# A change to a kernel

A Trainium2 kernel in Tile. Each change is traced through the code before it is run; then its result is given, and at the end why.

## The inputs

From the reference program:

~~~python
D_MODEL = 1024
BATCH = 1
SEQ = 512
DEPTH = 2
CTX_LEN = 256
GRID_W = 64
RWKV_HEADS = 8
RWKV_HEAD_DIM = 64
RWKV_W = RWKV_HEADS * RWKV_HEAD_DIM
DECAY_LORA = 64
ICLR_LORA = 64
GATE_LORA = 128
RWKV_COLS = 3 * RWKV_W + DECAY_LORA + ICLR_LORA + GATE_LORA
N_DIR = 2
DIFF_HEADS = 8
DIFF_HEAD_DIM = 32
DIFF_V_DIM = 2 * DIFF_HEAD_DIM
DIFF_QK = DIFF_HEADS * 2 * DIFF_HEAD_DIM
DIFF_W = DIFF_HEADS * DIFF_V_DIM
DIFF_COLS = 2 * DIFF_QK + DIFF_W
IN_COLS = RWKV_COLS + DIFF_COLS
MIX_W = RWKV_W + DIFF_W
D_FF = 4 * D_MODEL
Q_BLOCK = 128
ROPE_BASE = 10000.0
NORM_EPS = 1e-6
LNX_EPS = 64e-5
SUBLN_EPS = 1e-5
kernel_name = "hybrid_rwkv7_diffattn_dit"
_drawn_inputs = setup_inputs
def setup_inputs(seed: int = 0) -> dict:
    key = jax.random.key(seed)
    ks = jax.random.split(key, 32)
    f32 = jnp.float32
    D = D_MODEL
    nrm = lambda k, shape, s: jax.random.normal(k, shape, f32) * s
    return {
        "x": nrm(ks[0], (BATCH, SEQ, D), 1.0),
        "c": nrm(ks[1], (BATCH, D), 1.0),
        "ctx": nrm(ks[2], (BATCH, CTX_LEN, D), 1.0),
        "c_ctx": nrm(ks[3], (D,), 1.0),
        "ada_w": nrm(ks[4], (DEPTH, D, 6 * D), 0.5 * D ** -0.5),
        "ada_b": nrm(ks[5], (DEPTH, 6 * D), 0.02),
        "g_pre_mix": 1.0 + nrm(ks[6], (DEPTH, D), 0.02),
        "g_post_mix": 1.0 + nrm(ks[7], (DEPTH, D), 0.02),
        "g_pre_mlp": 1.0 + nrm(ks[8], (DEPTH, D), 0.02),
        "g_post_mlp": 1.0 + nrm(ks[9], (DEPTH, D), 0.02),
        "w_in": nrm(ks[10], (DEPTH, D, IN_COLS), D ** -0.5),
        "shift_mu": jax.random.uniform(ks[11], (DEPTH, RWKV_COLS), f32),
        "k_k": 0.85 + nrm(ks[12], (DEPTH, RWKV_W), 0.02),
        "k_a": 1.0 + nrm(ks[13], (DEPTH, RWKV_W), 0.02),
        "w0": jax.random.uniform(ks[14], (DEPTH, N_DIR, RWKV_W), f32, -3.0, 0.0),
        "w_b": nrm(ks[15], (DEPTH, N_DIR, DECAY_LORA, RWKV_W), 0.1),
        "a0": nrm(ks[16], (DEPTH, N_DIR, RWKV_W), 0.1),
        "a_b": nrm(ks[17], (DEPTH, N_DIR, ICLR_LORA, RWKV_W), 0.1),
        "g_b": nrm(ks[18], (DEPTH, GATE_LORA, RWKV_W), GATE_LORA ** -0.5),
        "r_k": nrm(ks[19], (DEPTH, RWKV_HEADS, RWKV_HEAD_DIM), 0.1),
        "lnx_g": 1.0 + nrm(ks[20], (DEPTH, RWKV_W), 0.02),
        "lnx_b": nrm(ks[21], (DEPTH, RWKV_W), 0.02),
        "lam_q1": nrm(ks[22], (DEPTH, DIFF_HEAD_DIM), 0.1),
        "lam_k1": nrm(ks[23], (DEPTH, DIFF_HEAD_DIM), 0.1),
        "lam_q2": nrm(ks[24], (DEPTH, DIFF_HEAD_DIM), 0.1),
        "lam_k2": nrm(ks[25], (DEPTH, DIFF_HEAD_DIM), 0.1),
        "subln_g": 1.0 + nrm(ks[26], (DEPTH, DIFF_V_DIM), 0.02),
        "w_out": nrm(ks[27], (DEPTH, MIX_W, D), MIX_W ** -0.5),
        "w_ff1": nrm(ks[28], (DEPTH, D, D_FF), D ** -0.5),
        "w_ff2": nrm(ks[29], (DEPTH, D_FF, D), D_FF ** -0.5),
    }
def setup_inputs(seed=0):
    import zlib
    import numpy as np
    out = dict(_drawn_inputs(seed))
    spreads = {}
    factors = {'g_pre_mix': 5.218,
     'g_post_mix': 6.535,
     'g_pre_mlp': 6.364,
     'g_post_mlp': 6.776,
     'k_k': 64.0,
     'k_a': 37.324,
     'a0': 5.614,
     'lnx_g': 64.0,
     'lnx_b': 64.0,
     'lam_q1': 8.0,
     'lam_k1': 8.0,
     'lam_q2': 46.644,
     'lam_k2': 23.642,
     'subln_g': 61.444}
    for name, (base, spread) in spreads.items():
        noise = np.random.default_rng([zlib.crc32(name.encode()), seed]).standard_normal(out[name].shape)
        drawn = base * np.exp(spread * noise) if base else spread * noise
        out[name] = jnp.asarray(drawn.astype(out[name].dtype))
    for name, factor in factors.items():
        out[name] = (out[name] * factor).astype(out[name].dtype)
    return out
~~~

## The kernel

This version passes the check below. Parts that the changes do not touch are left out, as marked.

~~~python
import math
from contextlib import ExitStack
from itertools import islice
import numpy as np
import concourse.bass as bass
import concourse.tile as tile
from concourse import mybir
F32 = mybir.dt.float32
F32R = mybir.dt.float32r
AF = mybir.ActivationFunctionType
ALU = mybir.AluOpType
AX = mybir.AxisListType
PSUM = bass.MemoryType.PSUM
DRAM = bass.MemoryType.DRAM
L = 2
D = 1024
T = 768
# ... lines 18 to 24 left out
POFF = {}
# ... lines 26 to 31 left out
DOFF = {}
# ... lines 33 to 44 left out
def shape_consts():
# ... lines 46 to 54 left out
    sr, tr = np.where(low, s, rev(s)), np.where(left, rev(t), t)
# ... lines 56 to 70 left out
def host_layout(inputs):
    g = {k: np.ascontiguousarray(v) for k, v in inputs.items()}
    A = {}
# ... lines 74 to 91 left out
    P = np.zeros((L, 128, NPC), np.float32)
# ... lines 93 to 114 left out
    def add(self, g):
        self.q.append(g)
# ... lines 117 to 135 left out
class K:
    def __init__(self, tc, I, out, dbg=None, stop=None):
        self.tc, self.nc, self.I, self.out = tc, tc.nc, I, out
# ... lines 139 to 141 left out
    def n(self, s):
        self.uid += 1
        return f"{s}_{self.uid}"
    def pool(self, es, name, bufs, space=None, side=None):
# ... lines 146 to 148 left out
        return es.enter_context(self.tc.tile_pool(name=self.n(name), bufs=bufs, reuse_waits="tile", **kw))
    def run(self):
        with ExitStack() as es:
# ... lines 152 to 155 left out
            self.dr = es.enter_context(self.tc.tile_pool(name="dr", bufs=1, space=DRAM))
# ... lines 157 to 161 left out
    def setup(self):
        nc, I = self.nc, self.I
# ... lines 164 to 168 left out
        self.ident, self.bones, self.hsel, self.mf, self.mb = (C(k) for k, _ in CCOLS)
        self.pw1 = self.cp.tile([128, 1], F32, name="pw")
# ... lines 171 to 174 left out
        nc.scalar.activation(th, cc, AF.Tanh, scale=0.5)
        nc.vector.tensor_scalar(th, th, 0.5, 0.5, ALU.mult, ALU.add)
        self.sc = self.cp.tile([128, 8, 32], F32, name="sc")
        nc.gpsimd.memset(self.sc, 0.0)
        nc.vector.tensor_tensor(self.sc[:, :, 0:2], cc, th, ALU.mult)
        self.pc, self.dc, self.nlam, self.mods = [], [], [], {}
        for l in range(L):
# ... lines 182 to 187 left out
            P, Q = (lambda k: p[:, slice(*POFF[k])]), (lambda k: d[:, slice(*DOFF[k])])
# ... lines 189 to 210 left out
    def Q(self, l, k):
        return self.dc[l][:, slice(*DOFF[k])]
# ... lines 213 to 217 left out
    def ada_half(self, l, ch, hf, ps, tag):
        nc = self.nc
        acc = ps.tile([128, 128], F32, name=self.n("adar"), tag=tag, bufs=1 if tag == "a" else 2)
        for kp in range(4):
            raw = self.raw(self.I["ada_w"][l, ch, hf, kp // 2][:, 2 * (kp % 2):2 * (kp % 2) + 2], [128, 2, 512])
            for k in range(2):
                for g in range(4):
                    nc.tensor.matmul(acc[32 * g:32 * g + 32, :], self.sc[:, 2 * kp + k, :],
                                     raw[:, k, g * 128:g * 128 + 128], start=(kp + k == 0), stop=(kp == 3 and k == 1),
                                     skip_group_check=True)
# ... lines 228 to 230 left out
    def ada_cols(self, l, kind, ps, tag="m"):
# ... lines 232 to 237 left out
        for hf in range(2):
            sl = slice(4 * hf, 4 * hf + 4)
            for s in range(2):
# ... lines 241 to 244 left out
                pt = ps.tile([128, 128], F32, name=self.n("adat"), tag=tag, bufs=1 if tag == "a" else 2)
# ... lines 246 to 256 left out
    def ada_rows(self, l, kind, ps, tag="m"):
# ... lines 258 to 271 left out
    def rstd(self, ss, n, eps, cols):
        nc = self.nc
        m = self.sm.tile([128, cols], F32, name=self.n("ms"), tag="ms")
        nc.vector.tensor_scalar(m, ss, 1.0 / n, eps, ALU.mult, ALU.add)
        r = self.sm.tile([128, cols], F32, name=self.n("rs"), tag="rs")
        nc.gpsimd.tensor_tensor(r, m, self.pw1.to_broadcast([128, cols]), ALU.pow)
        return r
# ... lines 279 to 284 left out
    def split_w(self, src, shape, raws=None, pool=None, tiles=None):
# ... lines 286 to 288 left out
        for i, raw in enumerate(raws or self.halves(src, shape)):
# ... lines 290 to 293 left out
    def mm3(self, out, pairs, step=8, start=True):
# ... lines 295 to 297 left out
        for i, (sh, sl, mh, ml) in enumerate(pairs):
            for j, (a, b) in enumerate(((sh, mh), (sh, ml), (sl, mh))):
                nc.tensor.matmul(out, a, b, start=(start and i == 0 and j == 0),
                                 stop=(i == n - 1 and j == 2), skip_group_check=not start)
# ... lines 302 to 304 left out
    def now(self, gen):
        for _ in gen:
            pass
    def new_hT(self):
        t = {}
        for g in (1, 0):
            for f in "hl":
                t[f, g] = self.hpool.tile([128, 4, T], F32R, name=self.n("h" + f), tag=f"h{f}{g}")
        self.hTg = t
        return [[t[f, k // 4][:, k % 4] for k in range(8)] for f in "hl"]
    def norm(self, x, xn, junk):
        nc = self.nc
        junk = junk()
        ss = self.sm.tile([128, 1], F32, name=self.n("ss"), tag="ss")
        nc.scalar.activation(junk, x, AF.Square, accum_out=ss)
        r = self.rstd(ss, 1024.0, 1e-6, 1)
        nc.vector.tensor_scalar(xn, x, r, None, ALU.mult)
    def norm_T(self, xn, group, mods, hT, pool, ps, toks):
# ... lines 323 to 327 left out
        for kt in range(8):
            pt = ps()
            for j in range(2):
                nc.tensor.transpose(pt[:, j], xn[j][:, kt * 128:kt * 128 + 128], self.ident)
            a, b = Am[:, kt, group:group + 1], Bm[:, kt, group:group + 1]
            h = cut(hh[kt])
            f = pool.tile([128, 2, 128], F32, name=self.n("hf"), tag="hf", bufs=3)
            if kt % 2:
                nc.scalar.activation(f, pt, AF.Identity, scale=a, bias=b)
                nc.gpsimd.tensor_copy(h, f)
            else:
                nc.scalar.activation(h, pt, AF.Identity, scale=a, bias=b)
                nc.vector.tensor_scalar(f, pt, a, b, ALU.mult, ALU.add)
            o = (nc.gpsimd if kt % 2 else nc.vector).tensor_tensor(cut(hl[kt]), f, h.bitcast(F32), ALU.subtract)
        self.normed = o.ins
    def layer(self, l):
        nc, I = self.nc, self.I
        last = l == L - 1
        if l == 0:
# ... lines 347 to 351 left out
            with ExitStack() as es:
# ... lines 353 to 357 left out
                xT = np_.tile([128, 8, T], F32, name="xT", bufs=1)
                gen = self.ada_cols(0, "mix", ps)
                next(gen)
                for i in range(6):
                    x = xp.tile([128, 1024], F32, name=self.n("x"), tag="x")
                    nc.scalar.dma_start(x, self.xsrc[i])
                    junk = np_.tile([128, 1024], F32, name=self.n("junk"), tag="junk", bufs=3)
                    ss = self.sm.tile([128, 1], F32, name=self.n("ss"), tag="ss")
                    nc.scalar.activation(junk, x, AF.Square, accum_out=ss)
                    r = self.rstd(ss, 1024.0, 1e-6, 1)
                    nc.vector.tensor_scalar(junk, x, r, None, ALU.mult)
                    for hf in range(2):
                        pt = ps.tile([128, 4, 128], F32, name=self.n("pt"), tag="pt")
                        for k in range(4):
                            kt = hf * 4 + k
                            nc.tensor.transpose(pt[:, k, :], junk[:, kt * 128:kt * 128 + 128], self.ident)
                        dst = xT[:, hf * 4:hf * 4 + 4, i * 128:i * 128 + 128]
                        if hf == 0:
                            nc.scalar.copy(dst, pt)
                        else:
                            nc.vector.tensor_copy(dst, pt)
                Am, Bm = self.mods[(0, "mix")]
                for q in gen:
                    if q is None:
                        continue
                    for kt in range(4 * q, 4 * q + 4):
                        f = np_.tile([128, T], F32, name=self.n("hf"), tag="hf", bufs=2)
                        for g, sl in ((1, slice(0, 256)), (0, slice(256, 768))):
                            a, b = Am[:, kt, g:g + 1], Bm[:, kt, g:g + 1]
                            nc.scalar.activation(hh[kt][:, sl], xT[:, kt, sl], AF.Identity, scale=a, bias=b)
# ... lines 388 to 390 left out
        if "dhT" in self.dbg and l == self.dbg.get("layer", 0):
            with ExitStack() as es:
                dp = self.pool(es, "dbgp", 2)
                for kt in range(8):
                    f = dp.tile([128, T], F32, name=self.n("df"), tag="df")
                    nc.vector.tensor_tensor(f, self.hT[0][kt].bitcast(F32), self.hT[1][kt].bitcast(F32), ALU.add)
                    nc.sync.dma_start(self.dbg["hT"][kt], f)
        if self.phase_wr(l, last):
# ... lines 399 to 403 left out
        self.phase_o(l, last)
        if self.stop == f"{l}o":
            return
        self.phase_f(l, last)
        if last:
            self.hes.close()
    def phase_wr(self, l, last):
        nc, tc, I = self.nc, self.tc, self.I
        hh, hl = self.hT
        dr = self.dr
        self.zd = dr.tile([17, 128, T], F32, name=f"zd{l}")
        zpos = lambda j: ZI(j // 4, j % 4) if j < 8 else j + 4
        self.gd = dr.tile([4, 128, T], F32, name=f"gd{l}")
        self.vnd = dr.tile([T, 512], F32, name=f"vnd{l}")
        self.od = dr.tile([8, 128, T], F32, name=f"od{l}")
        qd = [[dr.tile([128, T], F32, name=f"qd{l}_{j}_{s}") for s in range(2)] for j in range(8)]
        LAT, CTX, ALL = slice(256, 768), slice(0, 256), slice(0, 768)
        i0 = 2 if last else 0
        esl, esr, esp = ExitStack(), ExitStack(), ExitStack()
        wpw = [self.pool(esl, "wp", 1) for _ in range(2)]
# ... lines 424 to 429 left out
        ep = self.pool(esr, "ep", 2, side="right")
        p1 = self.pool(esr, "p1", 2, PSUM, side="right")
        psc = self.pool(esr, "psc", 2, PSUM, side="right")
        vn = vp.tile([128, 6, 512], F32, name=self.n("vn"))
# ... lines 434 to 443 left out
        def flush():
            while pend:
                pend.pop(0)()
# ... lines 447 to 456 left out
        def big(pairs, n):
            step = 6 if n == 512 else 12
            def products(ps):
                yield from ((1.3 for _ in self.mm3(ps, pairs, step)))
# ... lines 461 to 467 left out
        def run_posts(limit):
            k = 0
            while k < len(posts) and limit > 0:
                if posts[k][0] <= clock[0]:
                    yield from posts.pop(k)[1]()
# ... lines 473 to 475 left out
        def qk_post(j, raw, wc):
            def rot(ps):
                nc.tensor.matmul(ps, perm, raw[:, LAT], start=True, stop=True)
            def evac(ps):
# ... lines 480 to 482 left out
                def split():
                    nc.vector.tensor_tensor(raw[:, LAT], raw[:, LAT], t2, ALU.add)
                    rg = ALL if wc else LAT
                    h = zp.tile([128, T], F32, name=self.n("qh"), tag="zs")
                    lo = zp.tile([128, T], F32, name=self.n("ql"), tag="zr")
# ... lines 488 to 494 left out
        def qk_evac(j, sl, wc, box):
            def evac(ps):
                if not box:
                    box.append(zp.tile([128, T], F32, name=self.n("qraw"), tag="qraw"))
                nc.scalar.activation(box[0][:, sl], ps, AF.Copy, scale=32.0 ** -0.5 if j < 4 else 1.0)
# ... lines 500 to 502 left out
        def sums_post(q, sq, sl):
            def mm(ps):
                nc.tensor.matmul(ps, self.hsel[:, q * 8:q * 8 + 8], sq[:, sl], start=True, stop=True)
            def evac(ps):
                if q == 0 and sl is CTX:
                    sums.append(z1p.tile([8, T], F32, name=self.n("ssum"), tag="ssum"))
# ... lines 509 to 516 left out
        def rnorm_post():
            def mm(ps):
                for i in range(6):
                    nc.tensor.transpose(ps[:, i, :], sums[0][:, i * 128:i * 128 + 128], self.ident[0:8, 0:8])
            def evac(ps):
                rn = self.sm.tile([128, 48], F32, name=self.n("rn"), tag="rn", bufs=1)
                nc.vector.tensor_scalar(rn, ps.rearrange("p a b -> p (a b)"), 1e-24, None, ALU.max)
                nc.gpsimd.tensor_tensor(rn, rn, self.pw1.to_broadcast([128, 48]), ALU.pow)
# ... lines 525 to 530 left out
        def kk_post(q, g, r6, box):
            n3 = 4 if g == 0 else 2
            sl = slice(g * 512, g * 512 + n3 * 128)
            def mm(ps):
                if g == 0:
                    ex = zp.tile([128, 6, 2, 64], F32, name=self.n("ex"), tag="zs")
                    nc.vector.tensor_copy(ex, r6[:, :, 2 * q:2 * q + 2].unsqueeze(3).to_broadcast([128, 6, 2, 64]))
                    kr = zp.tile([128, T], F32, name=self.n("kr"), tag="qraw")
                    nc.sync.dma_start(kr, self.zd[ZI(1, q)])
                    box.extend([ex.rearrange("p i h c -> p (i h c)"), kr])
                for i in range(n3):
                    ti = g * 4 + i
                    nc.tensor.transpose(ps[:, i * 128:i * 128 + 128], box[0][:, ti * 128:ti * 128 + 128], self.ident)
# ... lines 544 to 549 left out
        def vt_post(q, g, zr, box):
            n3 = 4 if g == 0 else 2
            def mm(ps):
                if g == 0:
                    box.append(zp.tile([128, T], F32, name=self.n("vs"), tag="qraw"))
                for i in range(n3):
                    ti = g * 4 + i
                    nc.tensor.transpose(ps[:, i * 128:i * 128 + 128], zr[:, ti * 128:ti * 128 + 128], self.ident)
            def evac(ps):
                vs = box[0]
                nc.scalar.copy(vs[:, g * 512:g * 512 + n3 * 128], ps)
# ... lines 561 to 565 left out
        def gate_post(q, sl, zr, box, rg):
            def mm(ps):
                if sl is LAT:
                    box.append(zp.tile([128, T], F32, name=self.n("gs"), tag="qraw"))
                nc.tensor.matmul(ps, gb[:, q * 128:q * 128 + 128], zr[:, sl], start=True, stop=True)
            def evac(ps):
                nc.scalar.copy(box[0][:, sl], ps)
                if sl is CTX or last:
                    nc.sync.dma_start(self.gd[q, :, rg], box[0][:, rg])
            return lambda: unit([128, sl.stop - sl.start], small(mm, 0.9 if sl is LAT else 0.45), evac)
        def rw_evac(j, sl, wc, box):
            z = zpad
            mu1, muh = self.Q(l, "mu1")[:, j:j + 1], self.Q(l, "muh")[:, j:j + 1]
            o = 1 if sl is CTX else 3
            def evac(ps):
                if not box:
                    box.extend([zp.tile([128, T], F32, name=self.n("zr"), tag="zr"),
                                zp.tile([128, T], F32, name=self.n("zs"), tag="zs")])
                zr, s = box
                a, b = sl.start + o, sl.stop + o
                nc.scalar.copy(z[:, a:b], ps)
                nc.scalar.activation(zr[:, sl], ps, AF.Identity, scale=mu1)
# ... lines 588 to 590 left out
            def finish():
# ... lines 592 to 599 left out
                if 4 <= j < 8:
                    sq = zp.tile([128, T], F32, name=self.n("sq"), tag="zs")
                    nc.scalar.activation(sq, zr, AF.Square, scale=self.P(l, "kk")[:, j - 4:j - 3])
                    for x in (CTX, LAT):
                        posts.append((now, sums_post(j - 4, sq, x)))
# ... lines 605 to 608 left out
                if j == 13:
                    nc.scalar.activation(zr[:, rg], zr[:, rg], AF.Tanh, scale=0.5)
                    nc.vector.tensor_scalar(zr[:, rg], zr[:, rg], 0.5, 0.5, ALU.mult, ALU.add)
                    for q in range(4):
                        b2 = []
                        for x in ((LAT,) if last else (LAT, CTX)):
                            posts.append((now, gate_post(q, x, zr, b2, rg)))
            return evac
        def stream(order):
            loads = (r for p in order for r in self.halves(I["w_in"][l, p], [128, 8, 256]))
            ring = [next(loads) for _ in range(3)]
            def feed():
                for _ in range(2):
                    yield ring.pop(0)
                    ring.extend(islice(loads, 1))
            w = self.split_w(None, [128, 8, 256], feed(), wpw[0])
            for n, p in enumerate(order):
                wh, wl = w
                nxt = lambda: self.split_w(None, [128, 8, 256], feed(), wpw[(n + 1) % 2])
                if p >= 11:
# ... lines 629 to 631 left out
                    elif order[n - 1:n + 1] == [11, 12]:
# ... lines 633 to 636 left out
                    for i, b in turns:
# ... lines 638 to 644 left out
                        yield from unit([128, 256], big([(hh[k][:, tk], hl[k][:, tk], wb[0][:, k, :], wb[1][:, k, :])
                                                         for k in range(8)], 256),
                                        lambda ps, i=i, cs=cs: nc.scalar.copy(vn[:, i, cs], ps))
# ... lines 648 to 650 left out
                else:
                    for c in range(2):
                        cs = slice(c * 128, c * 128 + 128)
                        box = []
                        if p >= 7:
                            j = (p - 7) * 2 + c
                            wc = not (last and p < 9)
                            ev = qk_evac
                        else:
                            j = p * 2 + c
                            wc = not (last and (j < 4 or j == 13))
                            ev = rw_evac
                        for sl in (CTX, LAT) if wc else (LAT,):
                            m = sl.stop - sl.start
                            yield from unit([128, m], big([(wh[:, k, cs], wl[:, k, cs], hh[k][:, sl], hl[k][:, sl])
                                                           for k in range(8)], m), ev(j, sl, wc, box))
                            if c == 0 and sl is LAT and n + 1 < len(order):
                                w = self.split_w(None, [128, 8, 256], feed(), wpw[(n + 1) % 2])
                        clock[0] += 1
                        yield from run_posts(3)
                ended.add(p)
            while posts or pend:
                flush()
                clock[0] += 1
                yield from run_posts(100)
        def stacks(h):
            j, o = h // 2, (h % 2) * 64
            qs = st.tile([128, 2, T], F32R, name=self.n("qs"), tag="qs")
            ks = st.tile([128, 2, T], F32R, name=self.n("ks"), tag="ks")
            rg = LAT if last else ALL
            for b in range(4):
                nc.gpsimd.dma_start(qs[32 * b:32 * b + 32, :, rg],
                                    qd[j][b // 2][o:o + 64, rg].rearrange("(h p) t -> p h t", p=32))
                nc.gpsimd.dma_start(ks[32 * b:32 * b + 32, :, :],
                                    qd[4 + j][b % 2][o:o + 64, :].rearrange("(h p) t -> p h t", p=32))
            return qs, ks
        def stA(h, i, qs, ks):
# ... lines 688 to 694 stand in the diff
                    k1 = min(k0 + 512, nk * 128)
                    nc.tensor.matmul(sc[:, k0:k1], qs[:, br, tk], ks[:, br, k0:k1], start=True, stop=True)
                nm = self.sm.tile([128, 1], F32, name=self.n("nm"), tag="nm")
                nc.vector.tensor_reduce(nm, sc, AX.X, ALU.max, negate=True)
                ee = ep.tile([128, nk * 128], F32, name=self.n("e"), tag=f"e{br}")
                nc.scalar.activation(ee, sc, AF.Exp, bias=nm, accum_out=ls[:, br:br + 1])
                e.append(ee)
# ... lines 702 to 713 stand in the diff
                for k in range(k0, k1):
                    nc.tensor.transpose(pt[:, (k - k0) * 128:(k - k0) * 128 + 128],
                                        e[0][:, k * 128:k * 128 + 128], self.ident)
                if k0 == 0:
# ... lines 718 to 757 stand in the diff
        proj.until(lambda: all(("qk", j) in ended for j in (0, 1, 4, 5)))
        side = Fill()
        R = None
        items = [(h, i) for h in range(8) for i in range(i0, 6)]
        per = FILLS[l]
        sk = {0: stacks(0)}
        sa, sb, sn = [], [], Fill()
        for n in range(len(items) + 2):
            f = lambda: (proj(per) if proj.q else side(1))
            if not proj.q and esl is not None:
                esl.close()
                self.hes.close()
                esl = None
                if self.stop != f"{l}w":
                    R = self.recurrence(l, last, esp, side)
            if n < len(items):
                h, i = items[n]
                if i == i0 and h + 1 < 8:
                    if h == 3:
                        proj.until(lambda: 12 in ended)
                        proj.until(lambda: all(("qk", j) in ended for j in (2, 3, 6, 7)))
# ... lines 779 to 799 stand in the diff
            esl.close()
            self.hes.close()
            if self.stop != f"{l}w":
                R = self.recurrence(l, last, esp, side)
        if l == self.dbg.get("layer", 0):
            if "z" in self.dbg:
                for j in range(13):
                    nc.sync.dma_start(self.dbg["z"][j], self.zd[zpos(j)])
                for j in range(4):
                    nc.sync.dma_start(self.dbg["kk"][j], self.zd[ZI(2, j)])
                    nc.sync.dma_start(self.dbg["gate"][j], self.gd[j])
                    nc.sync.dma_start(self.dbg["odT"][j], self.od[4 + j])
                nc.sync.dma_start(self.dbg["vn"], self.vnd)
        esr.close()
        if R is None:
            return True
        R()
        esp.close()
        return False
    def recurrence(self, l, last, es, side):
        nc, tc, I, dr = self.nc, self.tc, self.I, self.dr
        tp = self.pool(es, "tp", 1)
        iv = self.pool(es, "iv", 1)
        pwp = self.pool(es, "prepw", 1)
        setp = [self.pool(es, "sets", 1) for _ in range(4)]
        one = self.pool(es, "one", 1)
        pms = [self.pool(es, "pmr", 1, PSUM) for _ in range(2)]
        def bank(shape):
            p = pms.pop(0)
            pms.append(p)
            return p.tile(shape, F32, name=self.n("pb"), tag="m")
        late = {}
        wab = pwp.tile([128, 2, 512], F32, name=self.n("wab"))
        nc.sync.dma_start(wab, I["wab"][l].rearrange("d p c -> p d c"))
        ltz = [tp.tile([128, 2, 128], F32, name=self.n("ltz")) for _ in range(2)]
# ... lines 835 to 841 left out
        sc = [one.tile([128, 4, 64], F32, name=self.n("sc")) for _ in range(2)]
# ... lines 843 to 847 left out
        def prep_a(n, d, pp):
            need_y = not (last and n < 2)
# ... lines 850 to 855 left out
            ld = tp.tile([128, 6, 128], F32, name=self.n("ld"), tag="ld", bufs=3)
# ... lines 857 to 859 left out
            for p in range(2):
                cs = slice((pp + p) * 128, (pp + p) * 128 + 128)
                nc.tensor.matmul(pw[:, p, :, :], wab[:, d, cs], lt, start=True, stop=True, skip_group_check=True)
            th = tp.tile([128, 2, 128], F32, name=self.n("th"), tag="th", bufs=2)
            ta = tp.tile([128, 2, 128], F32, name=self.n("ta"), tag="ta", bufs=2)
            q = d * 4 + pp
            for p in range(2):
                nc.scalar.activation(th[:, p, :], pw[:, p, 0, :], AF.Tanh, scale=0.5,
                                     bias=self.Q(l, "w0h")[:, q + p:q + p + 1])
            for p in range(2):
                nc.scalar.activation(ta[:, p, :], pw[:, p, 1, :], AF.Tanh, scale=0.5,
                                     bias=self.Q(l, "a0h")[:, q + p:q + p + 1])
            return ld, th, ta
        def prep_b(n, d, pp, ld, th, ta):
            need_y = not (last and n < 2)
            if pp == 0:
# ... lines 876 to 879 left out
                dcv = one.tile([128, 8], F32, name=self.n("dc"), tag=f"dc{d}", bufs=3)
# ... lines 881 to 892 left out
            sg = tp.tile([128, 4, 65], F32, name=self.n("sg"), tag="sg", bufs=2)
            nc.gpsimd.memset(sg[:, :, 0:1] if d == 0 else sg[:, :, 64:65], 0.0)
            nc.gpsimd.tensor_scalar(sg[:, :, off:off + 64], v4(th), 0.5, 0.5, ALU.mult, ALU.add)
            cs = tp.tile([128, 4, 65], F32, name=self.n("cs"), tag="cs", bufs=2)
# ... lines 897 to 901 left out
            ex = tp.tile([128, 4, 65], F32, name=self.n("ex"), tag="ex", bufs=2)
            nc.scalar.activation(ex, cs, AF.Exp, scale=-EM)
            xi = tp.tile([128, 4, 65], F32, name=self.n("xi"), tag="sg", bufs=2)[:, :, 0:64]
            nc.scalar.activation(xi, cs[:, :, off:off + 64], AF.Exp, scale=EM, bias=self.lh)
            yield
            m1 = th
            for p in range(2):
                nc.scalar.activation(m1[:, p, :], ta[:, p, :], AF.Identity, scale=self.P(l, "ka")[:, pp + p:pp + p + 1],
                                     bias=self.Q(l, "kac")[:, pp + p:pp + p + 1])
            nc.vector.tensor_tensor(m1, m1, k, ALU.mult)
            nc.vector.scalar_tensor_tensor(ta, ta, 1.0, kk, ALU.add, ALU.mult)
            BK = tp.tile([128, 4, 128], F32, name=self.n("BK"), tag="BK", bufs=2)
# ... lines 914 to 920 left out
            for hf in range(2):
                hs = slice(hf * 64, hf * 64 + 64)
                pgt = bank([128, 4, 128])
                for u in range(4):
                    nc.tensor.matmul(pgt[:, u, 0:nn], BK[hs, u, :], KR[hs, 2 * pp + u, 0:nn],
                                     start=True, stop=True, skip_group_check=True)
                nc.vector.tensor_tensor(G[:, us, hf, 0:nn], pgt[:, :, 0:nn],
                                        msk[:, 0:nn].unsqueeze(1).to_broadcast([128, 4, nn]), ALU.mult)
            yield
            pt = bank([128, 512])
            for u in range(4):
                nc.tensor.transpose(pt[:, u * 128:u * 128 + 128], BK[:, u, :], self.ident)
            nc.scalar.copy(BN[:, us, :].rearrange("p u t -> p (u t)"), pt)
# ... lines 934 to 936 left out
        def preps():
            todo = [(n, d, pp) for n in range(6) for d in range(2) for pp in (0, 2)]
            nxt = prep_a(*todo[0])
            for i, it in enumerate(todo):
# ... lines 941 to 964 left out
        def eliminate(N, W, n):
            for t in range(1, 31):
# ... lines 967 to 970 left out
                ve.tensor_tensor(prv, W[:, 0:k, t:t + 1].to_broadcast([128, k, w]),
                                        N[:, t:t + 1, t + 1:32].to_broadcast([128, k, w]), ALU.mult)
# ... lines 973 to 977 left out
        def inv(n):
            N = iv.tile([128, 32, 32], F32, name=self.n("N"), tag="N", bufs=2)
            W = iv.tile([128, 16, 32], F32, name=self.n("W"), tag="W", bufs=2)
# ... lines 981 to 993 left out
            nc.scalar.copy(R, W.rearrange("p s t -> p t s"))
# ... lines 995 to 998 left out
            TT = iv.tile([64, 16, 32], F32, name=self.n("TT"), tag="TT")
# ... lines 1000 to 1011 left out
        def merge(n):
            TT = tts.pop(n)
# ... lines 1014 to 1017 left out
            Z = iv.tile([64, 16, 32], F32, name=self.n("Z"), tag="Z")
            for u in range(16):
                nc.tensor.matmul(zps[e, u, :], Gs[0][a, u, 32:64], TT[a, u, :],
                                 start=True, stop=True, skip_group_check=True)
                nc.tensor.matmul(zps[a, u, :], Gs[1][e, u, 0:32], TT[e, u, :],
                                 start=True, stop=True, skip_group_check=True)
            nc.scalar.copy(Z.rearrange("p u (i r) -> p u r i", r=2), zps.rearrange("p u (r i) -> p u r i", r=2))
            nps = get([64, 16, 32])
            for u in range(16):
                nc.tensor.matmul(nps[a, u, :], Z[e, u, :], Gs[0][e, u, 32:64],
                                 start=True, stop=True, skip_group_check=True)
                nc.tensor.matmul(nps[e, u, :], Z[a, u, :], Gs[1][a, u, 0:32],
                                 start=True, stop=True, skip_group_check=True)
            nc.vector.tensor_copy(Gs[0][a, :, 32:64], nps[a])
            nc.scalar.copy(Gs[1][e, :, 0:32], nps[e])
        def step(n, j):
            need_y = not (last and n < 2)
# ... lines 1035 to 1037 left out
            for d in range(2):
                q = j if d == 0 else 1 - j
                t0 = tau(n, d) * 128 + q * 64
                uv = uvp.tile([128, 8, 64], F32, name=self.n("uv"), tag=f"uv{d}", bufs=2)
# ... lines 1042 to 1045 left out
            for d in range(2):
                s = S[d]
                q = s["q"]
                X = s["X"] = px[d].tile([128, 512], F32, name=self.n("X"), tag=f"X{d}")
                for h in range(8):
                    w = mw if h == 0 else 64
                    nc.tensor.matmul(X[0:w, h * 64:h * 64 + 64], s["G"][64:128, h - h % 2 + q, h % 2, 0:w],
                                     s["uv"][64:128, h, :], start=(h == 0), stop=False, skip_group_check=True)
                for p in range(4):
                    nc.tensor.matmul(X[0:mw, p * 128:p * 128 + 128], s["KR"][:, 2 * p + q, 0:mw], sbd[:, d, p, :],
                                     start=False, stop=False, skip_group_check=True)
                xs = s["xs"] = xsd[d]
                nc.scalar.mul(xs[0:64], X[0:64, :], -1.0)
                yield
            for d in range(2):
                s = S[d]
                up = us[:, d]
                for h in range(8):
                    nc.tensor.matmul(up[(h % 2) * 64:(h % 2) * 64 + 64, h // 2, :], s["G"][:, h - h % 2 + s["q"], h % 2, 0:64],
                                     s["xs"][:, h * 64:h * 64 + 64], start=True, stop=True, skip_group_check=True)
                for hf in range(2):
                    nc.scalar.copy(s["uv"][0:64, hf:8:2, :], up[hf * 64:hf * 64 + 64])
                yield
            if not final:
                for d in range(2):
# ... lines 1071 to 1073 left out
                    for h in range(8):
                        hs = slice((h % 2) * 64, (h % 2) * 64 + 64)
                        nc.tensor.matmul(sp[hs, h // 2, :], s["BN"][:, h - h % 2 + q, hs], s["uv"][:, h, :],
                                         start=True, stop=True, skip_group_check=True)
                    tt = uvp.tile([128, 4, 64], F32, name=self.n("st"), tag="st")
                    nc.vector.tensor_tensor(tt, sp, sc[d], ALU.add)
                    dcv = s["dc"][:, q:8:2].unsqueeze(2).to_broadcast([128, 4, 64])
                    nc.vector.tensor_tensor(sc[d], tt, dcv, ALU.mult)
                    for hf in range(2):
                        hs = slice(hf * 64, hf * 64 + 64)
                        nc.scalar.copy(sbd[hs, d, :, hs], sc[d][hs])
                    yield
            if need_y:
                for d in range(2):
                    s = S[d]
                    X = s["X"]
                    for h in range(8):
                        ks = slice(0, 64 if h == 0 else 128)
                        nc.tensor.matmul(X[64:128, h * 64:h * 64 + 64],
                                         s["G"][ks, h - h % 2 + s["q"], h % 2, 64:128],
                                         s["uv"][ks, h, :], start=False, stop=(h == 7), skip_group_check=True)
                    ti, hp = s["t0"] // 128, (s["t0"] // 64) % 2
                    if ti not in ytiles:
                        ytiles[ti] = [fp.tile([128, 512], F32, name=self.n("Y"), tag="Y", bufs=4), {}]
                    Yt, seen = ytiles[ti]
                    yo = Yt[hp * 64:hp * 64 + 64, :]
                    if hp not in seen:
                        seen[hp] = 1
                        nc.scalar.copy(yo, X[64:128, :])
                    else:
                        seen[hp] = 2
                        nc.vector.tensor_tensor(yo, X[64:128, :], yo, ALU.add)
# ... lines 1106 to 1108 left out
        def finish(ti):
# ... lines 1110 to 1113 left out
            if ti < 2:
                rk = fp.tile([128, 2, 4, 128], F32, name=self.n("frk"), tag="frk")
                v = fp.tile([128, 4, 128], F32, name=self.n("fv"), tag="fv")
                sq = fp.tile([128, 512], F32, name=self.n("ysq"), tag="ysq")
            else:
# ... lines 1119 to 1121 left out
                s = spare.pop(0)
                rk = s[:, 0:1024].rearrange("p (q j t) -> p q j t", q=2, j=4)
                v = s[:, 1024:1536].rearrange("p (j t) -> p j t", j=4)
                sq = s[:, 1536:2048]
# ... lines 1126 to 1130 left out
            s8 = self.sm.tile([128, 8], F32, name=self.n("y8"), tag="y8")
            nc.vector.tensor_reduce(s8, y3, AX.X, ALU.add)
            mn = self.sm.tile([128, 8], F32, name=self.n("mn"), tag="mn")
            nc.vector.tensor_scalar(mn, s8, -1.0 / 64, None, ALU.mult)
            nc.vector.tensor_tensor(y3, y3, mn.unsqueeze(2).to_broadcast([128, 8, 64]), ALU.add)
            nc.scalar.activation(sq, Yt, AF.Square)
            v8 = self.sm.tile([128, 8], F32, name=self.n("v8"), tag="v8")
            nc.vector.tensor_reduce(v8, sq.rearrange("p (h c) -> p h c", h=8), AX.X, ALU.add)
            rs = self.rstd(v8, 64.0, 64e-5, 8)
            nc.vector.tensor_tensor(y3, y3, rs.unsqueeze(2).to_broadcast([128, 8, 64]), ALU.mult)
            yield
            nc.gpsimd.tensor_tensor(r, r, k, ALU.mult)
            nc.gpsimd.tensor_tensor(r, r, self.P(l, "rk").rearrange("p (q c) -> p q c", q=2).unsqueeze(3).to_broadcast([128, 2, 2, 128]), ALU.mult)
# ... lines 1144 to 1149 left out
            pt = bank([128, 4, 128])
            for p in range(4):
                nc.tensor.transpose(pt[:, p, :], Yt[:, p * 128:p * 128 + 128], self.ident)
            o1 = sq.rearrange("p (j t) -> p j t", j=4)
            for p in range(4):
                nc.scalar.activation(o1[:, p, :], pt[:, p, :], AF.Identity, scale=self.P(l, "lng")[:, p:p + 1],
# ... lines 1156 to 1158 left out
            nc.sync.dma_start(self.od[0:4, :, tok].rearrange("j p t -> p j t"), o1)
# ... lines 1160 to 1165 left out
        def rest():
            nonlocal uvp, fp, px, us, xsd
            side.drain()
            setp.extend([self.pool(es, "sets", 1) for _ in range(2)])
            uvp = self.pool(es, "uvp", 2)
            xsd = [uvp.tile([128, 512], F32, name=self.n("xs"), bufs=1) for _ in range(2)]
# ... lines 1172 to 1174 left out
            pg, pa, *px = (self.pool(es, "pg", 1, PSUM) for _ in range(4))
# ... lines 1176 to 1186 left out
            for n in range(6):
# ... lines 1188 to 1190 left out
                elif n < 5:
                    self.now(inv(n + 1))
                for j in range(2):
                    nst = 0
                    for _ in step(n, j):
# ... lines 1196 to 1200 left out
                        for _ in range(4):
# ... lines 1202 to 1205 left out
                while done:
                    work.add(finish(done.pop(0)))
# ... lines 1208 to 1230 left out
    def phase_o(self, l, last):
        nc, tc, I, dr = self.nc, self.tc, self.I, self.dr
        pairs = ([] if last else [(0, 1)]) + [(3, 4), (2, 5)]
        tiles = [i for p in pairs for i in p]
# ... lines 1235 to 1237 left out
        with ExitStack() as es:
            olp = self.pool(es, "ol", 3)
            W = [self.w_tiles([128, 8, 256], self.pool(es, "wp", 1)) for _ in range(4)]
# ... lines 1241 to 1245 left out
            pt = lambda: ppt.tile([128, 2, 128], F32, name=self.n("pt"), tag="pt")
# ... lines 1247 to 1274 left out
                        pv = pm[units % 4].tile([128, 256], F32, name=self.n("po"), tag="po")
# ... lines 1276 to 1291 left out
    def phase_f(self, l, last):
        nc, tc, I, dr = self.nc, self.tc, self.I, self.dr
        hh, hl = self.hT
        hT = self.hTg
        i0 = 2 if last else 0
        groups = ([] if last else [(0, 1)]) + [(3, 4), (2, 5)]
        cut = lambda a, i, j: a.rearrange("p (i t) -> p i t", t=128)[:, i:j + 1:j - i]
        nt = (6 - i0) // 2
        W = nt * 128
        H = [slice((i0 + nt * a) * 128, (i0 + nt * a) * 128 + W) for a in range(2)]
        HS = [slice(0, W), slice(W, 2 * W)]
        add, sub = ALU.add, ALU.subtract
        with ExitStack() as es:
            sp = self.pool(es, "fs", 1)
            sq = [sp.tile([128, 2 * W], F32, name=self.n("fs")) for _ in range(4)]
# ... lines 1307 to 1420 left out
            def ff1(b, S):
                S1, S2, S3, S4 = S
                A = {(a, k): tuple(hT[f, k][:, :, H[a]] for f in "hl") for a in range(2) for k in range(2)}
# ... lines 1424 to 1438 left out
                X = times(A[0, 0], weights())
# ... lines 1440 to 1450 left out
                X = times(S3, weights())
# ... lines 1452 to 1469 left out
            A = {(a, k): [sq[2 * k + i][:, HS[a]] for i in range(2)] for a in range(2) for k in range(2)}
            def ff2(b):
# ... lines 1472 to 1492 left out
                C11, Z, Q, V = ([t[:, o:o + 512] for t in ts] for ts in (t0, t1) for o in (0, 512))
# ... lines 1494 to 1496 left out
                X = times(a11, weights())
# ... lines 1498 to 1584 left out
def kernel(**inputs):
    import concourse.bacc as bacc
    from concourse.bass_utils import run_bass_kernel_spmd
    A = host_layout(inputs)
    nc = bacc.Bacc("TRN2", target_bir_lowering=False, num_devices=1)
    I = {k: nc.dram_tensor("in_" + k, v.shape, mybir.dt.from_np(v.dtype), kind="ExternalInput").ap()
         for k, v in A.items()}
# ... lines 1592 to 1596 left out
~~~

## The check

Each version is built for the chip and then run in the instruction-level simulator with its race detector on. The run must end, and the outputs must be finite and agree with the reference within bounds. A version can fail by a data race, a semaphore race, a deadlock, NaN or inf, wrong values, a read of memory that it has not written, or a refusal by the build. The simulator fills memory that was never written with NaN and refuses most reads of bytes that still belong to an earlier tile. Tile gives a tile its slot at its first write; tiles of one tag take their slots in the order in which the code first writes them, while other ready work may be reordered; a deadlock over slots is found when the kernel is built. The race detector takes semaphore waits and drains, with what follows from them, as order. Queue order serves between TensorE's matmuls and transposes, except in the row-tile case below; on another engine it does not order a compute instruction's write after an earlier compute instruction's read, whatever the distance. It also counts as data races, when nothing orders them, two engines on one PSUM bank and 32-partition quadrant, reads included; two matmuls from different row tiles of one tiling mode into one bank and quadrant; and two Pool instructions in which different Q7 cores both read or both write the same 16 partitions, the cores being counted from each operand's start partition. A wait on an engine's compute instruction covers its earlier compute instructions. Most reads of SBUF or PSUM bytes last written under another tensor's name are refused, padding included.

## Change 1, to the kernel above

~~~diff
--- before.py
+++ after.py
@@ -688,7 +688,9 @@
             nk = 2 if i < 2 else 6
             tk = slice(i * 128, i * 128 + 128)
             e = []
-            ls = self.sm.tile([128, 2], F32, name=self.n("ll"), tag="ll")
+            if i == i0:
+                sums_of[h] = self.sm.tile([128, 2, 6 - i0], F32, name=self.n("ll"), tag="ll", bufs=3)
+            ls = sums_of[h][:, :, i - i0]
             for br in range(2):
                 sc = psc.tile([128, nk * 128], F32, name=self.n("sc"), tag="sc")
                 for k0 in range(0, nk * 128, 512):
@@ -702,12 +704,11 @@
             return h, i, nk, e, ls
         def stB(s):
             h, i, nk, e, ls = s
-            ri = self.sm.tile([128, 2], F32, name=self.n("ri"), tag="ri")
-            nc.vector.reciprocal(ri, ls)
             nr = self.sm.tile([128, 1], F32, name=self.n("nr"), tag="nr")
-            nc.vector.scalar_tensor_tensor(nr, ls[:, 0:1], self.nlam[l], ri[:, 1:2], ALU.mult, ALU.mult)
+            nc.vector.reciprocal(nr, ls[:, 1:2])
+            nc.vector.scalar_tensor_tensor(nr, ls[:, 0:1], self.nlam[l], nr, ALU.mult, ALU.mult)
             nc.vector.scalar_tensor_tensor(e[0], e[1], nr, e[0], ALU.mult, ALU.add)
-            pT = ep.tile([128, nk * 128], F32, name=self.n("pT"), tag="pT")
+            pT = ep.tile([128, nk * 128], F32, name=self.n("pT"), tag="pT", bufs=3)
             for k0 in range(0, nk, 4):
                 k1 = min(k0 + 4, nk)
                 pt = p1.tile([128, (k1 - k0) * 128], F32, name=self.n("ptr"), tag="tr")
@@ -718,40 +719,50 @@
                     nc.scalar.copy(pT[:, k0 * 128:k1 * 128], pt)
                 else:
                     nc.vector.tensor_copy(pT[:, k0 * 128:k1 * 128], pt)
-            return h, i, nk, pT, ri
-        ots = {}
-        def stC(s):
-            h, i, nk, pT, ri = s
-            if h // 2 not in ots:
-                ots[h // 2] = ap.tile([128, 6, 128], F32, name=self.n("ot"), tag="ot", bufs=2)
-            o = (h % 2) * 64
-            po = p1.tile([128, 64], F32, name=self.n("po"), tag="tr")
+            return h, i, nk, pT
+        ots, sums_of = {}, {}
+        nq = (6 - i0) // 2
+        def stC(pair):
+            h, i, nk, _ = pair[0]
+            if h not in ots:
+                ots[h] = ap.tile([128, nq, 128], F32, name=self.n("ot"), tag="ot", bufs=2)
+            po = p1.tile([128, 128], F32, name=self.n("po"), tag="tr")
             for k in range(nk):
-                nc.tensor.matmul(po, pT[:, k * 128:k * 128 + 128], vn[:, k, h * 64:h * 64 + 64],
-                                 start=(k == 0), stop=(k == nk - 1))
-            nc.scalar.activation(ots[h // 2][:, i, o:o + 64], po, AF.Identity, scale=ri[:, 0:1])
-        def subln(j):
-            o = ots[j][:, i0:6, :]
-            nt = 6 - i0
-            sq = ap.tile([128, nt, 128], F32, name=self.n("osq"), tag="so")
+                for t, s in enumerate(pair):
+                    nc.tensor.matmul(po[64 * t:64 * t + 64, :], vn[:, k, h * 64:h * 64 + 64],
+                                     s[3][:, k * 128:k * 128 + 128], start=(k == 0), stop=(k == nk - 1),
+                                     skip_group_check=True)
+            nc.scalar.copy(ots[h][:, (i - i0) // 2, :], po)
+        def subln(h):
+            o = ots.pop(h).rearrange("p i t -> p (i t)")
+            ll = sums_of.pop(h)
+            sq = ap.tile([128, nq * 128], F32, name=self.n("osq"), tag="so")
             nc.scalar.activation(sq, o, AF.Square)
-            s8 = self.sm.tile([128, 2 * nt], F32, name=self.n("s8"), tag="s8")
-            nc.vector.tensor_reduce(s8, sq.rearrange("p i (h c) -> p (i h) c", h=2), AX.X, ALU.add)
-            r = self.rstd(s8, 64.0, 1e-5, 2 * nt)
+            el = self.sm.tile([128, 2 * nq], F32, name=self.n("el"), tag="el")
+            nc.vector.scalar_tensor_tensor(el, ll[:, 0, :], 1e-5, ll[:, 0, :], ALU.mult, ALU.mult)
+            yield
+            ps = p1.tile([128, 2 * nq], F32, name=self.n("oss"), tag="tr")
+            for q in range(nq):
+                nc.tensor.matmul(ps[:, 2 * q:2 * q + 2], sq[:, q * 128:q * 128 + 128], self.hsel[:, 0:2],
+                                 start=True, stop=True, skip_group_check=True)
+            nc.vector.scalar_tensor_tensor(el, ps, 1.0 / 64, el, ALU.mult, ALU.add)
+            r = self.sm.tile([128, 2 * nq], F32, name=self.n("orr"), tag="orr")
+            nc.gpsimd.tensor_tensor(r, el, self.pw1.to_broadcast([128, 2 * nq]), ALU.pow)
             yield
             yield
-            o3 = o.rearrange("p i (h c) -> p (i h) c", h=2)
-            nc.vector.tensor_tensor(o3, o3, r.unsqueeze(2).to_broadcast([128, 2 * nt, 64]), ALU.mult)
+            rb = ap.tile([128, 2 * nq, 64], F32, name=self.n("orb"), tag="so")
+            nc.vector.tensor_copy(rb, r.unsqueeze(2).to_broadcast([128, 2 * nq, 64]))
             yield
-            oT = ap.tile([128, nt * 128], F32, name=self.n("oT"), tag="so")
-            for k0 in range(0, nt, 4):
-                k1 = min(k0 + 4, nt)
-                pt = p1.tile([128, (k1 - k0) * 128], F32, name=self.n("otp"), tag="tr")
-                for k in range(k0, k1):
-                    nc.tensor.transpose(pt[:, (k - k0) * 128:(k - k0) * 128 + 128], o[:, k, :], self.ident)
-                nc.scalar.activation(oT[:, k0 * 128:k1 * 128], pt, AF.Identity, scale=self.Q(l, "subs"))
-                yield
-            nc.sync.dma_start(self.od[4 + j, :, i0 * 128:T], oT)
+            pt = p1.tile([128, nq * 128], F32, name=self.n("otp"), tag="tr")
+            for q in range(nq):
+                nc.tensor.transpose(pt[:, q * 128:q * 128 + 128],
+                                    rb[:, 2 * q:2 * q + 2, :].rearrange("p i c -> p (i c)"), self.ident)
+            nc.vector.scalar_tensor_tensor(o, o, self.Q(l, "subs"), pt, ALU.mult, ALU.mult)
+            to = self.od[4 + h // 2, h % 2 * 64:h % 2 * 64 + 64, i0 * 128:T].rearrange(
+                "c (q i t) -> i c q t", i=2, t=128)
+            for t in range(2):
+                nc.sync.dma_start(to[t], o[64 * t:64 * t + 64].rearrange("c (q t) -> c q t", t=128))
+            yield
         proj = Fill()
         proj.add(stream(([7, 9, 11, 8, 10, 12] if l == 0 else [11, 12, 7, 9, 8, 10]) + [2, 3, 6, 0, 1, 4, 5]))
         proj.until(lambda: 11 in ended)
@@ -779,21 +790,24 @@
                     sk[h + 1] = stacks(h + 1)
                 sa.append(stA(h, i, *sk[h]))
                 f()
-            if sb:
-                c = sb.pop(0)
-                stC(c)
+            if len(sb) > 1:
+                stC(sb[:2])
+                if sb[1][1] == 5:
+                    sn.add(subln(sb[1][0]))
+                del sb[:2]
                 f()
-                sn(1)
-                if c[0] % 2 and c[1] == 5:
-                    sn.add(subln(c[0] // 2))
+                sn(2.5 if last else 1.5)
+            elif n > 1:
+                f()
+                sn(2.5 if last else 1.5)
             if sa and n > 0 and (n < len(items) and len(sa) > 1 or n >= len(items)):
                 sb.append(stB(sa.pop(0)))
                 f()
         while sb:
-            c = sb.pop(0)
-            stC(c)
-            if c[0] % 2 and c[1] == 5:
-                sn.add(subln(c[0] // 2))
+            stC(sb[:2])
+            if sb[1][1] == 5:
+                sn.add(subln(sb[1][0]))
+            del sb[:2]
         sn.drain()
         if esl is not None:
             proj.drain()
~~~

### Trace

1. The hunks, in order.
   - stA: the row sums `ls` become a view of a per-head tile `sums_of[h]`, [128, 2, 6-i0], tag "ll", bufs=3.
   - stB: `ri` goes, the reciprocal is written into `nr`, "pT" takes 3 slots, and the return loses `ri`.
   - stC: takes two items. It writes `po` [128, 128] (tag "tr") as channels by tokens, two column halves, and copies to `ots[h]` [128, nq, 128].
   - subln: per head. It uses `sq` and `rb` (tag "so"), `el`, `orr`, PSUM `ps` and `pt` (tag "tr"), and two stores to `od`.
   - Loop: stC runs on pairs, `sn` gets 1.5 or 2.5, and the tail consumes pairs.

2. Row sums. Is every column written before `subln` reads `ll[:, 0, :]`? In layer 0, i runs 0..5 and `accum_out=ls[:, br:br+1]` writes columns i-i0 = 0..5 for both br. In the last layer i is 2..5, giving columns 0..3 of 4. `subln(h)` is queued only after the pair ending in i=5, so all columns exist. `sums_of` is assigned before any call of stA, although the closure stands earlier in the file.

3. stB operands. `reciprocal(nr, ls[:, 1:2])` gives 1/l1. The next line gives (l0·nlam)·(1/l1), exactly the old value, with `nr` as both in1 and out at the same bytes. The following line takes `nr` as a pointer scalar. The Trainium skill's Vector engine page warns that DRAIN does not make such a read safe, so a semaphore is needed. These are Tile-tracked accesses to one tile, outside any critical block, and Tile emits that wait.

4. Pairing, by hand, layer 0, 48 items.
   - n=0: stA(0). n=1: stA(1), stB(0), sb=[0]. n=2: sb holds one, so the elif branch runs; then stB(1), sb=[0,1].
   - n=3: stC(0,1), then stB(2). n=7: stC(4,5) and `subln(0)` is added.
   - n=47: stC(44,45), stB(46). n=48: stB(47). n=49: stC(46,47) and `subln(7)`.

   Each head has 6 or 4 items, both even, so no pair crosses a head. Pairs are (0,1), (2,3), (4,5), with nk 2, 6, 6 for both members. The last layer has (2,3), (4,5). The tail `while sb` finds nothing left over.

5. Slots. "pT": stB(1) leaves two live, and stC(0,1) reads both before stB(2) writes a third. Three suffice. "e0"/"e1": at n=2 stA(2) needs the slot of item 0, whose last reads are in stB(0) at n=1. "ll": head 3 first writes at n=18, and head 0's last read is in the first stage of `subln(0)`, available from n=7. "ot", 2 slots: head 2 first writes at n=15, against `subln(0)` queued at n=7. That leaves eight `sn` calls, 12 units, for five yields. In the last layer head 2 writes at n=11 and `subln(0)` is queued at n=5: six calls, 15 units. The body of Fill is left out, so the exact accounting of a bare yield cannot be confirmed, yet the margin is about twofold.

6. stC in PSUM. lhsT is `vn[:, k, h*64:h*64+64]`, K=128, M=64; rhs is `pT`, N=128. The output is channel by token at partitions 64t..64t+63. Can the second group's start=True erase the first's bits? The Trainium skill's PSUM page gives the zero region as the bank times the written quadrants. t=0 touches quadrants 0 and 1, t=1 touches 2 and 3. Both contract from row 0 over 128 rows, so they are different column tiles of the same row tile, which may share a bank. The two accumulations stay apart.

7. Layout of `ots[h]`. Index (i-i0)//2 is 0, 1, 2 in layer 0 and 0, 1 in the last. Partition 64t+c holds channel c of token tile i0+2q+t. All nq blocks are written before `sq` reads them.

8. Arithmetic of the deferred division. The stored value is l0·o. The wanted result is o/sqrt(mean(o²)+1e-5), which equals l0·o/sqrt(mean((l0·o)²)+1e-5·l0²). `el` starts as (l0·1e-5)·l0, then adds ps/64, then goes to the power `pw1`, as `rstd` uses it. The identity holds.

9. The sums matmul. lhsT is `sq` block q, [128 partitions, 128 tokens]; rhs is `hsel[:, 0:2]`. `sums_post` uses `hsel[:, q*8:q*8+8]`, and `kk_post` reads heads 2q and 2q+1, so for q=0 columns 0 and 1 select the two partition halves. Column 2q+t therefore matches `ll[:, 0, 2q+t]`. Each matmul is a group of its own with disjoint columns, so clearing bits harms no accumulation. The fill of `hsel` is in left-out lines.

10. Range. Squares now carry l0², up to about 590000 times the old ones. Could an inf meet a zero of `hsel` and give NaN? That needs lambda large enough that its square is already near the fp32 limit. `lam_q2` and `lam_k2` are scaled to about 4.7 and 2.4, so their 32-term dot product has a spread near 62 before the exponential. The drawn value cannot be formed on paper; this remains an open possibility, with nothing showing it occurs.

11. The scale transpose. `rb[:, 2q:2q+2, :]` flattened is (i c), so its transpose puts r[token, 2q+t] at partition 64t+c, which matches `o`. `pt` is at most 384 fp32, 1536 bytes, within one bank. The final `scalar_tensor_tensor` has one tensor in SBUF, one in PSUM and a [P,1] SBUF scalar, so only one PSUM tensor input. `subs` previously scaled partitions (h c) with a gain over c, so both halves carry the same 64 gains. Pool's pow touches only SBUF tiles.

12. Stores. For layer 0, 768 columns split as q=3, i=2, t=128; for the last, 512 as q=2. `to[t]` is [64, nq, 128], and so is the source slice. Rows (h%2)·64.. of `od[4 + h//2]` are disjoint between heads. Each DMA steps partitions only in dim 0. The next user of the "ot" slot waits for these reads through Tile.

13. Space. "pT" adds 3072 bytes. "ot" shrinks by 3072 in layer 0 and 2048 in the last; "so" shrinks by at least 1536 and 1024. The sum does not grow in either layer. The small `sm` tiles change by at most some hundred bytes. PSUM tags and slots are unchanged: everything new uses "tr" and fits one bank. Each "tr" tile in `subln` is evacuated before the next yield, so no pending generator holds a bank.

14. Weighing. Slots, layouts, zero regions and operand rules all close. The riskiest new access is the pair of interleaved accumulations in one bank, closed by `po[64 * t:64 * t + 64, :]` placing them in separate quadrants. What remains is the numeric range of step 10 and the unseen Fill and `hsel` lines. The forecast is a pass.

Verdict before the run: it passes the check (chance of passing: 83 in 100).

### Result

The version passed the check. It also gave the right result on a Trainium2 chip.

## Why change 1 passed

A near version deadlocked:

~~~text
DeadlockException: Deadlock detected!
Tile ld_3534_18581 (needed by I-18582, InstDMACopy from kernel.py::872) is waiting for a slot of tag 'ld' of pool 'tp_3006' (bufs=3); all of that tag's slots are held by ld_3281_17547, ld_3506_18454, ld_3521_18520.
Tile ot_3343_17755 (needed by I-17769, InstTensorCopy from kernel.py::735) is waiting for a slot of tag 'ot' of pool 'ap_2634' (bufs=2); all of that tag's slots are held by ot_3177_17177, ot_3262_17470.
Tile osq_3415_17993 (needed by I-17994, InstActivation from kernel.py::740) is waiting for a slot of tag 'so' of pool 'ap_2634' (bufs=1); all of that tag's slots are held by orb_3372_17848.
[cut]
~~~

From that version to this one:

~~~diff
--- before.py
+++ after.py
@@ -797,8 +797,8 @@
                 del sb[:2]
                 f()
-                sn(1)
+                sn(2.5 if last else 1.5)
             elif n > 1:
                 f()
-                sn(1)
+                sn(2.5 if last else 1.5)
             if sa and n > 0 and (n < len(items) and len(sa) > 1 or n >= len(items)):
                 sb.append(stB(sa.pop(0)))
~~~

The easiest break is the two-slot tag "ot". In the last layer a head has 4 items, so `subln` has 4 trips per head to issue its five stages. The write of `ots[h]` for head h+2 needs the slot that the stage holding `nc.sync.dma_start(to[t], ...)` of head h frees.

The near version gave `sn(1)`: 4 units per head against 5 yields, if Fill charges one unit per yield (its body is left out). `subln(0)` is queued at n=5. By n=18 that makes 14 units, while three heads need 15. At n=19 `stC` comes before `sn`, so head 4's copy wants a slot while heads 2 and 3 hold both, and head 2's stores come later in the code.

The message shows this shape: an `ot` tile waits for a slot, both are held, and `osq` waits for the slot of an `orb` tile. Only the two `sn` lines differ. The last layer is likely, as the message names no layer. The reported tiles are probably of a later head: the `orb` tile, 3372, is numbered after the waiting `ot` tile, 3343, while by this count head 2's `rb` comes at n=18, before head 4's `ot`. The backlog grows by one unit per head, so from head 5 on the `rb` of the head two before also comes after the waiting `ot`. The waiting `ld` tile probably belongs to the same knot.

`sn(2.5 if last else 1.5)` gives 10 units per head in the last layer and 9 in layer 0, so no backlog grows. The rule comes from the stated slot order and the message. The PSUM side holds because `po[64 * t:64 * t + 64, :]` keeps the two groups in different quadrants, the PSUM page's zero region.

The trace in hindsight. The forecast was right. Step 5 decided it: its counts, 12 and 15 units for five yields, recount correctly, though it checked only the first heads and not the steady rate that separates the near version. It rested on the left-out Fill.

Step 13 is false in "2048 in the last": the old "ot" was [128, 6, 128] in both layers, 6144 bytes in two slots, and the new one takes 2048, so it shrinks by 4096. Its conclusion on space stands.

Step 9 rested on the left-out fill of `hsel`. Step 10 left the numeric range open. The pass settles both for the tested inputs, and the Fill doubt for this schedule.

To carry over. When work behind a tag with few slots is split into stages drained a few per loop trip, compare stages per head with units per head in the shortest layer, and follow any backlog to the last heads, because a slot's releasing reads must not wait, through slots or slot order, for the write that reuses it or for work behind that write.
